# A change to a kernel

A Trainium2 kernel in Tile. Each change is traced through the code before it is run; then its result is given, and at the end why.

## The inputs

From the reference program:

~~~python
D_MODEL = 1024
BATCH = 1
SEQ = 1024
DEPTH = 1
CHUNK = 64
EPS = 1e-6
D_FF = 2816
S5_WIDTH = D_MODEL
S5_GROUP = 16
S5_GROUPS = S5_WIDTH // S5_GROUP
S5_STATE = 64
D_INNER = 2 * D_MODEL
SSD_HEADDIM = 64
SSD_HEADS = D_INNER // SSD_HEADDIM
SSD_GROUPS = 8
SSD_HPG = SSD_HEADS // SSD_GROUPS
SSD_STATE = 128
CONV_K = 4
CONV_DIM = D_INNER + 2 * SSD_GROUPS * SSD_STATE
N_BRANCH = 2
IN_SPLITS = (S5_WIDTH, D_INNER, CONV_DIM, SSD_HEADS, N_BRANCH * D_MODEL)
D_IN = S5_WIDTH + D_INNER + CONV_DIM + SSD_HEADS + N_BRANCH * D_MODEL
kernel_name = "hybrid_s5_ssd_gated_macaron"
~~~

The reference program's inputs, by name, type and shape:

~~~text
x: float32 [1, 1024, 1024]
ffn1_norm: float32 [1, 1024]
ffn1_w_gate: float32 [1, 1024, 2816]
ffn1_w_up: float32 [1, 1024, 2816]
ffn1_w_down: float32 [1, 2816, 1024]
mix_norm: float32 [1, 1024]
w_in: float32 [1, 1024, 9248]
conv_w: float32 [1, 4, 4096]
conv_b: float32 [1, 4096]
s5_A_re: float32 [1, 64, 64]
s5_A_im: float32 [1, 64, 64]
s5_log_dt: float32 [1, 64]
s5_B_re: float32 [1, 64, 64, 16]
s5_B_im: float32 [1, 64, 64, 16]
s5_C_re: float32 [1, 64, 16, 64]
s5_C_im: float32 [1, 64, 16, 64]
s5_D: float32 [1, 1024]
s5_w_glu: float32 [1, 1024, 1024]
s5_b_glu: float32 [1, 1024]
ssd_A_log: float32 [1, 32]
ssd_dt_bias: float32 [1, 32]
ssd_D: float32 [1, 32]
ssd_norm: float32 [1, 2048]
w_proj_s5: float32 [1, 1024, 1024]
w_proj_ssd: float32 [1, 2048, 1024]
b_gate: float32 [1, 2048]
w_out: float32 [1, 1024, 1024]
ffn2_norm: float32 [1, 1024]
ffn2_w_gate: float32 [1, 1024, 2816]
ffn2_w_up: float32 [1, 1024, 2816]
ffn2_w_down: float32 [1, 2816, 1024]
final_norm: float32 [1024]
~~~

## The kernel

This version passes the check below. Parts that the changes do not touch are left out, as marked.

~~~python
from contextlib import ExitStack
import concourse.bass as bass
import concourse.tile as tile
from concourse import mybir
F32 = mybir.dt.float32
F32R = mybir.dt.float32r
I32 = mybir.dt.int32
AF = mybir.ActivationFunctionType
ALU = mybir.AluOpType
PSUM = bass.MemoryType.PSUM
DRAM = bass.MemoryType.DRAM
D = 1024
L = 1024
KT = 8
NH = 2
TW = 512
DFF = 2816
# ... lines 18 to 24 stand in the diff
NCONST, NCP = 528, 272
INV2PI = 0.15915494309189535
PI2A = 6.28125
PI2B = 1.9340515136718750e-3
# ... lines 29 to 33 left out
U0, Z0, XS0, B0, C0, G0 = 0, 8, 24, 40, 48, 56
# ... lines 35 to 39 left out
class Block:
    def __init__(self, tc, I, ctx):
        self.tc, self.nc, self.I, self.ctx = tc, tc.nc, I, ctx
        nc = self.nc
        pool = lambda name, bufs, **kw: ctx.enter_context(tc.tile_pool(name=name, bufs=bufs, reuse_waits="tile", **kw))
# ... lines 45 to 52 stand in the diff
        nc.scalar.dma_start(out=self.consts, in_=I["consts"][:, 0:NCP])
        self.ident = self.consts[:, 0:128]
        self.tri = self.consts[:, 128:256]
        self.mask16 = self.consts[:, 256:272]
        self.ones = cp.tile([128, 128], F32, name="ones")
        nc.gpsimd.memset(self.ones, 1.0)
        self.gains = cp.tile([128, 4 * KT], F32, name="gains")
        nc.scalar.dma_start(out=self.gains, in_=I["gains"])
        self.bgate = cp.tile([128, 16], F32, name="bgate")
        nc.scalar.dma_start(out=self.bgate, in_=I["bgate"])
        self.bglu = cp.tile([128, 8], F32, name="bglu")
        nc.scalar.dma_start(out=self.bglu, in_=I["bglu"])
        for b in (self.bgate, self.bglu):
            nc.vector.tensor_scalar(out=b, in0=b, scalar1=0.5, scalar2=None, op0=ALU.mult)
        self.magic = cp.tile([128, 8], I32, name="magic")
        nc.gpsimd.memset(self.magic, 0x5F3759DF)
    def nm(self, s):
        self.nname += 1
        return f"{s}_{self.nname}"
    def pool(self, name, bufs, **kw):
        return self.tc.tile_pool(name=name, bufs=bufs, reuse_waits="tile", **kw)
    def unit(self, src):
        nc = self.nc
        raw = self.wp.tile([128, 1024], F32, name=self.nm("wraw"), tag="raw", bufs=2)
        nc.sync.dma_start(out=raw, in_=src)
        res = []
        for i in range(2):
            r = raw[:, i * TW:(i + 1) * TW]
            hi = self.wp.tile([128, TW], F32R, name=self.nm("whi"), tag="whi", bufs=3)
            nc.scalar.copy(hi, r)
            lo = self.wp.tile([128, TW], F32R, name=self.nm("wlo"), tag="wlo", bufs=3)
            nc.vector.tensor_tensor(out=lo, in0=r, in1=hi.bitcast(F32), op=ALU.subtract)
            res.append((hi, lo))
        return res
    def mm3(self, ps, whi, wlo, xhi, xlo, first, last):
        t = self.nc.tensor
        t.matmul(ps, lhsT=whi, rhs=xhi, start=first, stop=False)
        t.matmul(ps, lhsT=whi, rhs=xlo, start=False, stop=False)
        t.matmul(ps, lhsT=wlo, rhs=xhi, start=False, stop=last)
    def split(self, src, pool, tag, bufs=None):
        nc = self.nc
        kw = dict(bufs=bufs) if bufs else {}
        hi = pool.tile([128, TW], F32R, name=self.nm(tag + "h"), tag=tag + "h", **kw)
        nc.scalar.copy(hi, src)
        lo = pool.tile([128, TW], F32R, name=self.nm(tag + "l"), tag=tag + "l", **kw)
        nc.vector.tensor_tensor(out=lo, in0=src, in1=hi.bitcast(F32), op=ALU.subtract)
        return hi, lo
    def rstd_bcast(self, sums, n, rbs=None):
# ... lines 101 to 115 left out
        t1, nv = col("nt"), col("nhv")
        nc.vector.tensor_scalar(out=nv, in0=v, scalar1=-0.5, scalar2=None, op0=ALU.mult)
        for _ in range(3):
# ... lines 119 to 128 left out
            rb = rbs[i] if rbs else p.tile([128, TW], F32, name=self.nm("rb"), tag="nrb", bufs=2)
# ... lines 130 to 138 left out
            sq = self.np_.tile([128, TW], F32, name=self.nm("sq"), tag="nsq", bufs=2)
            nc.scalar.activation(sq, x, AF.Square)
            self.tt(sums[0], sums[0], sq, ALU.add, nc.gpsimd)
    def norm(self, x, gidx, rp, by_half=False):
        nc = self.nc
        hs = [[None] * KT for _ in range(NH)]
        ss = [[], []]
        rb = [rp.tile([128, TW], F32, name=self.nm("rbm"), tag="rbm", bufs=2) for _ in range(NH)]
        def one(k, hf):
            gc = self.gains[:, gidx * KT + k:gidx * KT + k + 1]
            hi = self.hp.tile([128, TW], F32R, name=self.nm("hh"), tag="hh", bufs=16)
            nc.scalar.activation(hi, x[k][hf], AF.Copy, scale=gc)
            lo = self.hp.tile([128, TW], F32R, name=self.nm("hl"), tag="hl", bufs=16)
            self.stt(lo, x[k][hf], gc, hi.bitcast(F32), ALU.mult, ALU.subtract)
            hs[hf][k] = (hi, lo)
            self.sumsq(ss[hf], x[k][hf], k)
        if by_half:
            for hf in range(NH):
                for k in range(KT):
                    one(k, hf)
                self.rstd_bcast(ss[hf:hf + 1], D, rb[hf:hf + 1])
        else:
            for k in range(KT):
                for hf in range(NH):
                    one(k, hf)
            self.rstd_bcast(ss, D, rb)
        return hs, rb
    def lin(self, u, h, by_half=False):
        res = [self.psA.tile([128, TW], F32, name=self.nm("ps"), tag="a") for _ in range(NH)]
        for i, hf in [(i, hf) for hf in range(NH) for i in range(2)] if by_half else \
                [(i, hf) for i in range(2) for hf in range(NH)]:
            hi, lo = u[i]
            for k in range(4):
                c = slice(k * 128, (k + 1) * 128)
                kk = 4 * i + k
                self.mm3(res[hf], hi[:, c], lo[:, c], h[hf][kk][0], h[hf][kk][1], kk == 0, kk == KT - 1)
        return res
    def down(self, src, act, by_half=False):
# ... lines 177 to 186 left out
    def wino_prep(self, h, rb, tp, pool, keep=None):
        G, A, S, M = self.nc.gpsimd, ALU.add, ALU.subtract, ALU.mult
        self.ops = {"B11": h[0][:4], "B21": h[0][4:], "B22": h[1][4:], "T4": h[1][:4], "T1": [], "T2": [], "T3": []}
        ops = self.ops
        p2 = [tp.tile([128, TW], F32, name=self.nm("p2"), tag="p2", bufs=2) for _ in range(NH)]
        for hf in range(NH):
# ... lines 193 to 198 left out
                t = tp.tile([128, TW], F32, name=self.nm("tb"), tag=f"tb{i}{hf}", bufs=1 if (i, hf) != (1, 0) else 4)
# ... lines 200 to 228 left out
    def wsplit(self, src):
        hi = self.wp.tile([128, TW], F32R, name=self.nm("whi"), tag="whi", bufs=3)
        self.nc.scalar.copy(hi, src)
        lo = self.wp.tile([128, TW], F32R, name=self.nm("wlo"), tag="wlo", bufs=3)
        self.tt(lo, src, hi.bitcast(F32), ALU.subtract)
        return hi, lo
    def wino(self, src, ops, fp, cbufs=8):
        nc, G = self.nc, self.nc.gpsimd
        A, S = ALU.add, ALU.subtract
        raw = []
        for i in range(2):
            r = self.wp.tile([128, 1024], F32, name=self.nm("wraw"), tag="raw", bufs=2)
            nc.sync.dma_start(out=r, in_=src[i])
            raw += [r[:, 0:TW], r[:, TW:2 * TW]]
        a11, a12, a21, a22 = raw
        s1, s2, s3 = (fp.tile([128, TW], F32, name=self.nm("ws"), tag="ws", bufs=3) for _ in range(3))
        self.tt(s1, a21, a22, A, G)
        self.tt(s2, s1, a11, S, G)
        self.tt(s3, a11, a21, S, G)
        tmp = lambda: fp.tile([128, TW], F32, name=self.nm("ct"), tag="ct", bufs=cbufs)
        def prod(w, b):
            ps = self.psA.tile([128, TW], F32, name=self.nm("pw"), tag="a")
            hi, lo = w
            for k in range(4):
                c = slice(k * 128, (k + 1) * 128)
                self.mm3(ps, hi[:, c], lo[:, c], ops[b][k][0], ops[b][k][1], k == 0, k == 3)
            return ps
# ... lines 256 to 264 stand in the diff
        self.tt(s2, a12, s2, S, G)
# ... lines 266 to 271 stand in the diff
        yield 1, 1, c22
        self.tt(c12, p, c12, A)
        p = prod(self.wsplit(a22), "T4")
        self.tt(c21, c21, p, S)
        yield 1, 0, c21
        p = prod(self.wsplit(s2), "B22")
        self.tt(c12, p, c12, A)
        yield 0, 1, c12
    def silu(self, s, pg, rb):
        self.tt(s, pg, rb, ALU.mult)
        self.nc.scalar.activation(s, s, AF.Silu)
        self.tt(s, s, rb, ALU.mult)
    def ffn_chunk(self, c, x, h, rb, pre, fp, tp, step, w0=None):
        nc = self.nc
        M = ALU.mult
        src = [self.I[pre + s][2 * c:2 * c + 2] for s in ("gate", "up")]
        act = [[None] * 2 for _ in range(NH)]
        for ft in range(2):
# ... lines 290 to 295 left out
            for hf, pu in enumerate(self.lin(self.unit(src[1][ft]), h)):
                self.tt(sil[hf], pu, sil[hf], M)
                act[hf][ft] = self.split(sil[hf], fp, "a", bufs=4)
            step()
        self.ffn_down(c, x, pre, act, step=step)
    def ffn_down(self, c, x, pre, act, final=False, step=None):
        for m, hf, ps in self.down(self.I[pre + "down"][2 * c:2 * c + 2], act, final):
            self.stt(x[m][hf], ps, 0.5, x[m][hf], ALU.mult, ALU.add)
            if step and m % 2 and hf:
                step()
    def ffn_wino(self, chunks, x, rb, pre, fp, tp):
        nc = self.nc
        M = ALU.mult
        gate, up = self.I[pre + "gate"], self.I[pre + "up"]
        prev = None
# ... lines 311 to 323 stand in the diff
        self.ffn_down(c, x, pre, prev, pre == "f2")
    def ffn(self, x, h, rb, pre, nplain, after, side=None, w0=None):
        NC = NF // 2
        with self.pool("f" + pre, 1) as fp:
            if side:
                with self.pool("s5a", 1) as pa, self.pool("s5b", 1) as pb, self.pool("fs" + pre, 1) as ps:
                    gen = side(pa, pb)
                    for c in range(nplain - 1):
                        self.ffn_chunk(c, x, h, rb, pre, fp, ps, lambda: next(gen, None), w0 if c == 0 else None)
                    for _ in gen:
                        pass
            with self.pool("wt" + pre, 1) as wt:
                with self.pool("ft" + pre, 1) as ps, self.pool("tb" + pre, 1) as tb:
                    gen = self.wino_prep(h, rb, tb, wt)
                    next(gen)
                    self.ffn_chunk(nplain - 1, x, h, rb, pre, fp, ps, lambda: next(gen, None))
                with self.pool("wx" + pre, 1) as wx:
                    self.ffn_wino(range(nplain, NC), x, rb, pre, fp, wx)
                with self.pool("na" + pre, 1) as self.np_:
                    return after()
    def ts(self, out, x, s1, op0, s2=None, op1=None, eng=None):
        kw = dict(op1=op1) if op1 is not None else {}
        (eng or self.nc.vector).tensor_scalar(out=out, in0=x, scalar1=s1, scalar2=s2, op0=op0, **kw)
    def tt(self, out, a, b, op, eng=None):
        (eng or self.nc.vector).tensor_tensor(out=out, in0=a, in1=b, op=op)
    def stt(self, out, a, s, b, op0, op1):
        self.nc.vector.scalar_tensor_tensor(out=out, in0=a, scalar=s, in1=b, op0=op0, op1=op1)
    def exp(self, tmp, out, x):
        M, A, S = ALU.mult, ALU.add, ALU.subtract
# ... lines 353 to 367 left out
        self.stt(q, q, 1.0, bi.bitcast(F32), A, M)
        self.ts(bi, k, 127.0, A, 8388608.0, M)
        self.tt(out, q, bi.bitcast(F32), M)
    def mix_consts(self, cp):
        nc, I = self.nc, self.I
        self.convw = cp.tile([128, 160], F32, name="convw")
        nc.sync.dma_start(out=self.convw, in_=I["convw"])
        self.ssdn = cp.tile([128, 16], F32, name="ssdn")
        nc.sync.dma_start(out=self.ssdn, in_=I["ssdn"])
        self.dhead = cp.tile([128, 16], F32, name="dhead")
        nc.sync.dma_start(out=self.dhead, in_=I["dhead"])
        nc.vector.tensor_scalar(out=self.dhead, in0=self.dhead, scalar1=0.5, scalar2=None, op0=ALU.mult)
        cm = cp.tile([128, 5, 256], F32, name="cm")
        nc.sync.dma_start(out=cm, in_=self.cmD)
# ... lines 382 to 390 stand in the diff
        nc.scalar.copy(whi, wd)
        wlo = self.wp.tile([128, TW], F32R, name="wdtl", tag="wlo", bufs=3)[:, 0:256]
        self.tt(wlo, wd, whi.bitcast(F32), ALU.subtract)
        dtT = []
        for hf in range(NH):
            ps = self.psA.tile([128, TW], F32, name=self.nm("psdt"), tag="a")
# ... lines 397 to 410 stand in the diff
        nc.scalar.dma_start(out=cc, in_=I["consts"][:, NCP:NCONST])
        tric, suf = cc[:, 0:128], cc[:, 128:256]
        pt = self.psB.tile([128, TW], F32, name=self.nm("pt"), tag="b")
        for c in range(NCH):
            nc.tensor.transpose(pt[:, c * 32:(c + 1) * 32], dtT[c // 4][0:32, (c % 4) * 128:(c % 4 + 1) * 128],
                                self.ident[0:32, 0:32])
        v = tmp("dtv", n)
        r3 = lambda a: a.rearrange("p (c h) -> p c h", h=32)
        self.tt(r3(v), r3(pt[:, 0:n]), bc(par[:, 0:32], NCH, 1), A)
        e = tmp("spe", n + 32)
        self.ts(e[:, 0:n], v, -1.0, M)
        self.tt(e[:, 0:n], e[:, 0:n], v, ALU.min)
        nc.vector.tensor_copy(e[:, n:n + 32], par[:, 32:64])
        self.exp(tmp, e, e)
# ... lines 425 to 452 left out
        at = tmp("acT", 256)
        nc.scalar.copy(at, pa[:, 0:256])
        self.acD = self.dr.tile([NCH * NG, 512], F32, name="acD")
# ... lines 456 to 458 left out
        dec3 = cp.tile([128, 3 * n], F32, name="dec3")
        nc.scalar.copy(dec3[:, 0:2 * n], pc)
        nc.scalar.copy(dec3[:, 2 * n:3 * n], pd[:, 0:n])
        self.ea, self.dec, self.de = (dec3[:, i * n:(i + 1) * n] for i in range(3))
        self.exp(tmp, dec3[:, 0:2 * n], dec3[:, 0:2 * n])
        self.exp(tmp, self.de, self.de)
        self.ts(self.ea, self.ea, 0.5, M)
        self.cmD = self.dr.tile([128, 5, n], F32, name="cmD")
# ... lines 467 to 499 stand in the diff
        M, A, S = ALU.mult, ALU.add, ALU.subtract
        st = None
        for c in range(NCH):
            hf, o = c // 4, (c % 4) * 128
            sl = slice(o, o + 128)
# ... lines 505 to 511 stand in the diff
            nc.scalar.activation(e, e, AF.Exp, scale=-1.0)
            T = self.psB.tile([128, TW], F32, name=self.nm("T"), tag="b")
            pe.matmul(T[:, 384:512], lhsT=Bt[:, sl], rhs=Ct[:, sl], start=True, stop=True)
            pe.transpose(T[:, 0:128], x0[:, sl], self.ident)
            pe.transpose(T[:, 128:256], x1[:, sl], self.ident)
            pe.transpose(T[:, 256:384], Bt[:, sl], self.ident)
            cb = sp.tile([128, 128], F32, name=self.nm("cb"), tag="cb", bufs=2)
            self.stt(cb, T[:, 384:512], 0.25, self.tri, M, M)
            xdt = sp.tile([128, 256], F32, name=self.nm("xdt"), tag="xdt", bufs=2)
            self.tt(h4(xdt), h4(T[:, 0:256]), bc(self.dth[:, col], 64, 2), M)
            self.tt(h4(e), h4(e), bc(cb, 4, 1), M)
            Y = self.psB.tile([128, TW], F32, name=self.nm("Y"), tag="b")
            for hh in range(4):
                q = slice(hh * 64, (hh + 1) * 64)
# ... lines 526 to 553 left out
    def ssd_z(self, g):
        out = [[None] * 2 for _ in range(NH)]
        for hf in range(NH):
            for i in range(2):
                z = self.spB.tile([128, TW], F32, name=self.nm("z"), tag="z", bufs=4)
                self.nc.sync.dma_start(out=z, in_=self.zD[2 * g + i, hf])
                out[hf][i] = z
        return out
    def ssd_y(self, g, z, xb, sp):
        nc = self.nc
        M, A, S = ALU.mult, ALU.add, ALU.subtract
        out = [[None] * 2 for _ in range(NH)]
        for hf in range(NH):
            for i in range(2):
                ft = 2 * g + i
# ... lines 569 to 575 stand in the diff
                nc.scalar.activation(hi, zz, AF.Copy, scale=gcol)
                lo = self.spB.tile([128, TW], F32R, name=self.nm("yl"), tag="yl", bufs=4)
                self.stt(lo, zz, gcol, hi.bitcast(F32), M, S)
                out[hf][i] = (hi, lo)
        return out
    def ssd_proj(self, g, y, acc, ap):
        nc = self.nc
        for m, hf, ps in self.down(self.I["w_pssd"][2 * g:2 * g + 2], y):
            if g == 0:
                acc[m][hf] = ap.tile([128, TW], F32, name=self.nm("acc"), tag="acc")
# ... lines 586 to 607 stand in the diff
        for v in shape[1:]:
            n *= v
        names = "abc"[:len(shape) - 1]
        def tmp():
            t = p.tile([128, n], F32, name=self.nm(tag), tag=tag, bufs=3)
            if len(names) == 1:
                return t
            pat = "p (" + " ".join(names) + ") -> p " + " ".join(names)
            return t.rearrange(pat, **{c: v for c, v in zip(names, shape[1:])})
        t1, t2, t3 = tmp(), tmp(), tmp()
        self.tt(t1, ai, bi, M, eng)
        self.tt(t2, ar, br, M, eng)
        self.tt(t3, ar, bi, M, eng)
        t4 = tmp()
# ... lines 622 to 628 left out
    def s5_params(self, p, p2):
        nc, I, pe = self.nc, self.I, self.nc.tensor
        M, A, S = ALU.mult, ALU.add, ALU.subtract
        G = nc.gpsimd
# ... lines 633 to 636 left out
        dt, mag, th, k, r = col("s5dt"), col("s5mag"), col("s5th"), col("s5k"), col("s5r")
        tmp = lambda nme, n, dt=F32: p.tile([128, 32], dt, name=self.nm(nme), tag=nme, bufs=1)
# ... lines 639 to 706 left out
        for _ in range(3):
# ... lines 708 to 752 left out
            wt = p2.tile([128, 2, 512], F32, name=self.nm("wt"), tag="wt", bufs=1)
# ... lines 754 to 767 left out
        prev = None
        for ft in range(9):
# ... lines 770 to 772 left out
            prev = cur
    def s5_load(self, ft, p):
        nc = self.nc
        win = p.tile([128, 2, 512], F32, name=self.nm("win"), tag="win", bufs=1)
        nc.sync.dma_start(out=win, in_=self.winD[ft])
        K = p.tile([128, 8, 128], F32, name=self.nm("K"), tag="K", bufs=1)
        src = self.kD[ft].rearrange("(g m) c -> m g c", m=16)
        for j in range(8):
            nc.sync.dma_start(out=K[16 * j:16 * j + 16], in_=src[:, :, 128 - 16 * j:256 - 16 * j])
        wo = self.wo
        for g2 in range(2):
            nc.sync.dma_start(out=wo[64 * g2:64 * g2 + 64, :, :, 128 * g2:128 * g2 + 128],
                                in_=self.woD[ft, 64 * g2:64 * g2 + 64])
        E = p.tile([128, 2, 512], F32, name=self.nm("E"), tag="E", bufs=1)
        nc.sync.dma_start(out=E, in_=self.eD[ft])
        uT = p.tile([128, L], F32, name=self.nm("uT"), tag="uT", bufs=1)
        nc.sync.dma_start(out=uT, in_=self.uD[ft])
        return win, K, wo, E, uT
# ... lines 791 to 799 left out
    def s5_scan(self, ft, recs, p):
        nc, pe = self.nc, self.nc.tensor
        M, A, S = ALU.mult, ALU.add, ALU.subtract
        win, K, wo, E, uT = recs
        us = uT.rearrange("p (c j) -> p j c", j=8)
        uc = p.tile([128, L], F32, name=self.nm("uc"), tag="uc", bufs=2)
        for b in range(2):
            ps = self.psB.tile([128, TW], F32, name=self.nm("pu"), tag="b")
            for j in range(4):
# ... lines 809 to 814 stand in the diff
            for g in range(4):
# ... lines 816 to 821 stand in the diff
            for q in range(4):
                for g2 in range(2):
                    pe.matmul(ps[64 * g2:64 * g2 + 64, q * 128:(q + 1) * 128],
                              lhsT=win[:, i, q * 128 + 64 * g2:q * 128 + 64 * g2 + 64], rhs=U[:, 2 * q + g2, :],
                              start=True, stop=True)
            sin.append(ps)
        tl = lambda: p.tile([128, TW], F32, name=self.nm("s5t"), tag="s5t", bufs=S5T)
        Er, Ei = E[:, 0], E[:, 1]
        pr, t1, pi, t2 = tl(), tl(), tl(), tl()
        self.tt(pr, Er, sin[0], M)
        self.tt(t2, Ei, sin[0], M)
        self.tt(t1, Ei, sin[1], M)
        self.tt(pi, Er, sin[1], M)
        self.tt(pr, pr, t1, A, nc.gpsimd)
# ... lines 836 to 838 left out
        self.tt(q3(m8), bc(self.mask01, 4, 1), bc(self.m8[:, 4 * ft:4 * ft + 4], 128, 2), M, nc.gpsimd)
# ... lines 840 to 843 left out
        for i in range(2):
            s = p.tile([128, TW], F32, name=self.nm("sp"), tag="s5s", bufs=2)
            nc.gpsimd.memset(q3(s)[:, :, 0:1], 0.0)
            sp_.append(s)
        x1, x2 = tl(), tl()
        self.tt(x1, Er, qr, M)
        self.tt(x2, Ei, qi, M)
        self.tt(q3(sp_[0])[:, :, 1:128], q3(x1)[:, :, 0:127], q3(x2)[:, :, 0:127], S, nc.gpsimd)
        x3, x4 = tl(), tl()
# ... lines 853 to 858 stand in the diff
            for qq in range(2):
                q = 2 * b + qq
                for i in range(2):
                    pe.matmul(ps[:, qq * 256:qq * 256 + 256], lhsT=sp_[i][:, q * 128:(q + 1) * 128], rhs=wo[:, i, q, :],
                              start=(i == 0), stop=False)
                for g2 in range(2):
                    g = 2 * q + g2
                    pe.matmul(ps[:, qq * 256 + g2 * 128:qq * 256 + g2 * 128 + 128], lhsT=U[:, g, :], rhs=K[:, g, :],
# ... lines 867 to 872 stand in the diff
            for j in range(4):
                pe.transpose(ps[:, j * 128:(j + 1) * 128], yc[:, (4 * b + j) * 128:(4 * b + j + 1) * 128], self.ident)
# ... lines 875 to 881 stand in the diff
        rb = self.rb
        keep = self.dr.tile([4, 2, 128, TW], F32, name="keepD")
# ... lines 884 to 973 stand in the diff
    def block(self, out):
        nc, I = self.nc, self.I
        def xtiles(p, src):
            x = [[p.tile([128, TW], F32, name=self.nm("x"), tag=f"x{m}{hf}") for hf in range(NH)] for m in range(KT)]
            for hf in range(NH):
                for m in range(KT):
                    nc.sync.dma_start(out=x[m][hf], in_=src[m, hf])
            return x
        self.dr = self.ctx.enter_context(self.tc.tile_pool(name="dr", bufs=1, space=DRAM))
# ... lines 983 to 1013 stand in the diff
                        self.tt(x[m][hf], ps, x[m][hf], ALU.add)
                h, rb = self.norm(x, 2, rbp)
        self.ffn(x, h, rb, "f2", NPL2, lambda: self.last_norm(x, out))
    def last_norm(self, x, out):
        nc, G = self.nc, self.nc.gpsimd
        for hf in range(NH):
            ss = []
            on_pool = (0, 2, 4, 5, 6) if hf == 0 else (1, 4)
            gain = lambda m: self.gains[:, 3 * KT + m:3 * KT + m + 1]
            for m in range(KT):
                self.sumsq(ss, x[m][hf], m)
                if m in on_pool:
                    nc.scalar.activation(x[m][hf], x[m][hf], AF.Copy, scale=gain(m))
            with self.tc.high_priority(200):
                rb = self.rstd_bcast([ss], D)[0]
# ... lines 1029 to 1064 left out
    after, upto = i[:, None] > 63, i[:, None] <= i[None, :]
# ... lines 1066 to 1111 left out
~~~

## The check

Each version is built for the chip and then run in the instruction-level simulator with its race detector on. The run must end, and the outputs must be finite and agree with the reference within bounds. A version can fail by a data race, a semaphore race, a deadlock, NaN or inf, wrong values, a read of memory that it has not written, or a refusal by the build. The simulator fills memory that was never written with NaN and refuses most reads of bytes that still belong to an earlier tile. Tile gives a tile its slot at its first write; tiles of one tag take their slots in the order in which the code first writes them, while other ready work may be reordered; a deadlock over slots is found when the kernel is built.

## Change 1, to the kernel above

~~~diff
--- before.py
+++ after.py
@@ -18,7 +18,12 @@
 NF = DFF // 128
 EPS = 1e-6
 NG = 8
-UPLAIN = 4
+UPLAIN = 6
+STH = 1
+HELD = 4
+DTJOB = 4
+DTPRI = 800
+FILL = 1, 1, 5, 1
 S5T = 5
 NPL1, NPL2 = 6, 1
 NCH = 8
@@ -45,8 +50,8 @@
         self.cp = pool("cp", 1)
         self.wp = pool("wp", 2)
         self.hp = None
-        self.psA = pool("psA", 5, space=PSUM)
-        self.psB = pool("psB", 3, space=PSUM)
+        self.psA = pool("psA", 4, space=PSUM)
+        self.psB = pool("psB", 4, space=PSUM)
         self.nname = 0
         cp = self.cp
         self.consts = cp.tile([128, NCP], F32, name="consts")
@@ -256,9 +261,11 @@
         p = prod(self.wsplit(a11), "B11")
         c11 = tmp()
         nc.scalar.copy(c11, p)
+        yield None
         p = prod(self.wsplit(s2), "T2")
         c12 = tmp()
         self.tt(c12, p, c11, A)
+        yield None
         p = prod(self.wsplit(a12), "B21")
         self.tt(c11, p, c11, A)
         yield 0, 0, c11
@@ -266,6 +273,7 @@
         p = prod(self.wsplit(s3), "T3")
         c21 = tmp()
         self.tt(c21, p, c12, A)
+        yield None
         p = prod(self.wsplit(s1), "T1")
         c22 = tmp()
         self.tt(c22, p, c21, A)
@@ -311,13 +319,13 @@
         for c in chunks:
             u = slice(2 * c, 2 * c + 2)
             sil = {}
-            for ft, hf, s in self.wino(gate[u], self.ops, tp):
+            for ft, hf, s in filter(None, self.wino(gate[u], self.ops, tp)):
                 self.silu(s, s, rb[hf])
                 sil[ft, hf] = s
             if prev:
                 self.ffn_down(c - 1, x, pre, prev)
             prev = [[None] * 2 for _ in range(NH)]
-            for ft, hf, p in self.wino(up[u], self.ops, tp):
+            for ft, hf, p in filter(None, self.wino(up[u], self.ops, tp)):
                 s = sil[ft, hf]
                 self.tt(s, p, s, M)
                 prev[hf][ft] = self.split(s, fp, "a", bufs=4)
@@ -382,9 +390,6 @@
         self.dth, self.acum, self.ea, self.dec, self.de = (cm[:, i] for i in range(5))
     def ssd_dt_in(self, h, rb, tp):
         nc, I = self.nc, self.I
-        size = lambda nme: 512 if nme in ("dtT", "et", "ek", "eq", "eb") else 288 if nme == "spe" else 256
-        self.tmp = lambda nme, n=512, dt=F32: tp.tile([128, size(nme)], dt, name=self.nm(nme), tag=nme,
-                                                      bufs=2 if nme == "dtT" else 1)[:, 0:n]
         wd = self.wp.tile([128, 2 * TW], F32, name="wdt", tag="raw", bufs=2)[:, 0:256]
         nc.sync.dma_start(out=wd, in_=I["wdt"])
         whi = self.wp.tile([128, TW], F32R, name="wdth", tag="whi", bufs=3)[:, 0:256]
@@ -397,14 +402,19 @@
             for k in range(KT):
                 c = slice(k * 32, (k + 1) * 32)
                 self.mm3(ps[0:32, :], whi[:, c], wlo[:, c], h[hf][k][0], h[hf][k][1], k == 0, k == KT - 1)
-            dtT.append(self.tmp("dtT"))
-            self.tt(dtT[hf][0:32, :], ps[0:32, :], rb[hf][0:32, :], ALU.mult)
-        return dtT
-    def ssd_dt(self, dtT, cp):
+            t = tp.tile([32, TW], F32, name=self.nm("dtT"), tag="ue", bufs=2)
+            self.tt(t, ps[0:32, :], rb[hf][0:32, :], ALU.mult)
+            nc.sync.dma_start(out=self.dtD[hf], in_=t)
+    def ssd_dt(self, cp):
         nc, I = self.nc, self.I
         M, A, S = ALU.mult, ALU.add, ALU.subtract
         n = NCH * 32
-        tmp = self.tmp
+        size = lambda nme: 512 if nme in ("dtT", "et", "ek", "eq", "eb") else 288 if nme == "spe" else 256
+        self.tmp = tmp = lambda nme, n=512, dt=F32: cp.tile([128, size(nme)], dt, name=self.nm(nme), tag=nme,
+                                                            bufs=2 if nme == "dtT" else 1)[:, 0:n]
+        dtT = [tmp("dtT") for _ in range(NH)]
+        for hf in range(NH):
+            nc.sync.dma_start(out=dtT[hf][0:32, :], in_=self.dtD[hf])
         par = tmp("dtpar", 64)
         nc.scalar.dma_start(out=par, in_=I["dtpar"])
         cc = tmp("dtconst", 256)
@@ -467,33 +477,50 @@
         for i, t in enumerate((self.dth, self.acum)):
             nc.sync.dma_start(out=self.cmD[:, i], in_=t)
         nc.sync.dma_start(out=self.cmD[:, 2:5], in_=dec3.rearrange("p (a b) -> p a b", a=3))
+    def ssd_conv(self, g, key, hf, src, prev, sp, tail=False):
+        nc = self.nc
+        M, A = ALU.mult, ALU.add
+        t = {"x0": 2 * g, "x1": 2 * g + 1, "B": 16 + g, "C": 24 + g}[key]
+        cw = [self.convw[:, t * 5 + i:t * 5 + i + 1] for i in range(5)]
+        xp = sp.tile([128, TW + 3], F32, name=self.nm("xp"), tag="xp", bufs=2)
+        if hf == 0:
+            nc.gpsimd.memset(xp[:, 0:3], 0.0)
+        else:
+            nc.scalar.copy(xp[:, 0:3], prev)
+        self.tt(xp[:, 3:TW + 3], src, self.rb[hf], M)
+        v = sp.tile([128, TW], F32, name=self.nm("xbc"), tag="xbc" + key, bufs=4 if key[0] == "x" else 3)
+        nc.scalar.activation(v, xp[:, 3:TW + 3], AF.Identity, scale=cw[3], bias=cw[4])
+        for i in range(3):
+            self.stt(v, xp[:, i:i + TW], cw[i], v, M, A)
+        th = sp.tile([128, TW], F32, name=self.nm("th"), tag="th", bufs=STH)
+        nc.scalar.activation(th, v, AF.Tanh, scale=0.5)
+        self.stt(v, th, 1.0, v, A, M)
+        if hf == 0 and tail:
+            prev = sp.tile([128, 3], F32, name=self.nm("tail"), tag="tail", bufs=2)
+            nc.scalar.copy(prev, xp[:, TW:TW + 3])
+            return v, prev
+        return v, xp[:, TW:TW + 3]
     def ssd_in(self, g, h, sp):
-        nc = self.nc
-        M, A = ALU.mult, ALU.add
         out = {}
-        for key, u, t in (("x0", XS0 + 2 * g, 2 * g), ("x1", XS0 + 2 * g + 1, 2 * g + 1), ("B", B0 + g, 16 + g),
-                          ("C", C0 + g, 24 + g)):
+        for key, u in (("x0", XS0 + 2 * g), ("x1", XS0 + 2 * g + 1), ("B", B0 + g), ("C", C0 + g)):
             w = self.unit(self.I["w_in"][u])
-            cw = [self.convw[:, t * 5 + i:t * 5 + i + 1] for i in range(5)]
-            prev = None
-            res = []
+            xp, res = None, []
             for hf, ps in enumerate(self.lin(w, h)):
-                xp = sp.tile([128, TW + 3], F32, name=self.nm("xp"), tag="xp", bufs=2)
-                if hf == 0:
-                    nc.gpsimd.memset(xp[:, 0:3], 0.0)
-                else:
-                    nc.scalar.copy(xp[:, 0:3], prev[:, TW:TW + 3])
-                self.tt(xp[:, 3:TW + 3], ps, self.rb[hf], M)
-                prev = xp
-                v = sp.tile([128, TW], F32, name=self.nm("xbc"), tag="xbc" + key, bufs=4 if key[0] == "x" else 3)
-                self.ts(v, xp[:, 3:TW + 3], cw[3], M, cw[4], A)
-                for i in range(3):
-                    self.stt(v, xp[:, i:i + TW], cw[i], v, M, A)
-                th = sp.tile([128, TW], F32, name=self.nm("th"), tag="th", bufs=2)
-                nc.scalar.activation(th, v, AF.Tanh, scale=0.5)
-                self.stt(v, th, 1.0, v, A, M)
+                v, xp = self.ssd_conv(g, key, hf, ps, xp, sp)
                 res.append(v)
             out[key] = res
+        return out
+    def ssd_in_wino(self, g, sp, wx, cbufs):
+        w = self.I["w_in"]
+        out = {}
+        for keys, u in ((("x0", "x1"), (XS0 + 2 * g, XS0 + 2 * g + 1)), (("B", "C"), (B0 + g, C0 + g))):
+            got, prev = {}, {}
+            for i, hf, c in filter(None, self.wino([w[j] for j in u], self.ops, wx, cbufs)):
+                got[i, hf] = c
+                for q in range(NH):
+                    if (i, q) in got and len(out.get(keys[i], [])) == q:
+                        v, prev[i] = self.ssd_conv(g, keys[i], q, got[i, q], prev.get(i), sp, True)
+                        out.setdefault(keys[i], []).append(v)
         return out
     def ssd_scan(self, g, xb, sp):
         nc, pe = self.nc, self.nc.tensor
@@ -505,7 +532,7 @@
             x0, x1, Bt, Ct = (xb[k][hf] for k in ("x0", "x1", "B", "C"))
             col = slice(c * 32 + 4 * g, c * 32 + 4 * g + 4)
             h4 = lambda a: a.rearrange("p (h i) -> p h i", h=4)
-            e = self.spB.tile([128, 512], F32, name=self.nm("e"), tag="e", bufs=3)
+            e = sp.tile([128, 512], F32, name=self.nm("e"), tag="e", bufs=2)
             nc.sync.dma_start(out=e, in_=self.acD[c * NG + g:c * NG + g + 1, :].to_broadcast([128, 512]))
             self.tt(h4(e), bc(self.acum[:, col], 128, 2), h4(e), S, eng=nc.gpsimd)
             nc.scalar.activation(e, e, AF.Relu)
@@ -569,7 +596,7 @@
                 gcol = self.ssdn[:, ft:ft + 1]
                 zz = z[hf][i]
                 self.stt(zz, zz, 0.5, xb["x%d" % i][hf], M, M)
-                sq = sp.tile([128, TW], F32, name=self.nm("sq"), tag="th", bufs=2)
+                sq = sp.tile([128, TW], F32, name=self.nm("sq"), tag="th", bufs=STH)
                 nc.scalar.activation(sq, zz, AF.Square)
                 self.tt(self.sss[hf], self.sss[hf], sq, A, eng=nc.gpsimd)
                 hi = self.spB.tile([128, TW], F32R, name=self.nm("yh"), tag="yh", bufs=4)
@@ -586,22 +613,25 @@
                 nc.scalar.copy(acc[m][hf], ps)
             else:
                 self.tt(acc[m][hf], ps, acc[m][hf], ALU.add)
-    def ssd(self, h, acc, sp, ap, cp):
+    def ssd(self, h, xb, acc, sp, ap):
         nc = self.nc
         self.sss = []
         for hf in range(NH):
             s = ap.tile([128, TW], F32, name=f"sss{hf}", bufs=1)
             nc.gpsimd.memset(s, 0.0)
             self.sss.append(s)
-        xb = self.ssd_in(0, h, sp)
         for g in range(NG):
             z = self.ssd_z(g)
-            nxt = self.ssd_in(g + 1, h, sp) if g + 1 < NG else None
-            with self.tc.high_priority(2000):
-                self.ssd_scan(g, xb, sp)
+            nxt = self.ssd_in(g + 1, h, sp) if g + 1 < NG else self.glu(sp)
+            if g:
+                with self.tc.high_priority(2000):
+                    self.ssd_scan(g, xb, sp)
             y = self.ssd_y(g, z, xb, sp)
+            if g == NG - 1:
+                out = self.glu_out(sp)
             self.ssd_proj(g, y, acc, ap)
             xb = nxt
+        return out
     def cmul(self, p, outr, outi, ar, ai, br, bi, shape, eng=None, tag="cm", neg=False):
         M, A, S = ALU.mult, ALU.add, ALU.subtract
         n = 1
@@ -809,6 +839,7 @@
                 pe.transpose(ps[:, j * 128:(j + 1) * 128], us[:, 4 * b + j, :], self.ident)
             nc.scalar.copy(uc.rearrange("c (g j m) -> c j g m", g=8, j=8)[:, 4 * b:4 * b + 4],
                            ps.rearrange("c (j g m) -> c j g m", j=4, g=8))
+        yield FILL[0]
         U = p.tile([128, 8, 128], F32, name=self.nm("U"), tag="U", bufs=1)
         for b in range(2):
             ps = self.psB.tile([128, TW], F32, name=self.nm("pv"), tag="b")
@@ -816,6 +847,7 @@
                 gg = 4 * b + g
                 pe.transpose(ps[:, g * 128:(g + 1) * 128], uc[:, gg * 128:(gg + 1) * 128], self.ident)
             nc.scalar.copy(U[:, 4 * b:4 * b + 4, :].rearrange("p g c -> p (g c)"), ps)
+        yield FILL[1]
         sin = []
         for i in range(2):
             ps = self.psB.tile([128, TW], F32, name=self.nm("psi"), tag="b")
@@ -853,6 +885,7 @@
         self.tt(x3, Er, qi, M)
         self.tt(x4, Ei, qr, M)
         self.tt(q3(sp_[1])[:, :, 1:128], q3(x3)[:, :, 0:127], q3(x4)[:, :, 0:127], A, nc.gpsimd)
+        yield FILL[2]
         yc = p.tile([128, L], F32, name=self.nm("yc"), tag="uc", bufs=2)
         for b in range(2):
             ps = self.psB.tile([128, TW], F32, name=self.nm("py"), tag="b")
@@ -867,6 +900,7 @@
                               start=False, stop=(g2 == 1))
             nc.scalar.copy(yc.rearrange("c (j g m) -> c g j m", g=8, j=8)[:, 4 * b:4 * b + 4],
                            ps.rearrange("c (g j m) -> c g j m", g=4, j=8))
+        yield FILL[3]
         gt = p.tile([128, L], F32, name=self.nm("gt"), tag="uc", bufs=2)
         for b in range(2):
             ps = self.psB.tile([128, TW], F32, name=self.nm("pg"), tag="b")
@@ -875,7 +909,7 @@
             nc.scalar.activation(gt.rearrange("p (c j) -> p j c", j=8)[:, 4 * b:4 * b + 4, :],
                                  ps.rearrange("p (j c) -> p j c", j=4), AF.Gelu_apprx_tanh)
         nc.scalar.dma_start(out=self.gD[ft], in_=gt)
-    def pre_phase(self, h):
+    def pre_phase(self, h, ctx, ctx2):
         nc, I = self.nc, self.I
         M, A = ALU.mult, ALU.add
         w = I["w_in"]
@@ -884,90 +918,122 @@
         self.uD = self.dr.tile([8, 128, L], F32, name="uD")
         self.zD = self.dr.tile([16, NH, 128, TW], F32, name="zD")
         self.thD = self.dr.tile([16, NH, 128, TW], F32, name="thD")
-        with self.pool("dtp", 1, side="right") as dtp:
-            self.ssd_dt(self.ssd_dt_in(h, rb, dtp), dtp)
-        with self.pool("wtm", 1) as wt:
-            with self.pool("tbm", 1) as tb, self.pool("ftm", 1) as fp:
-                gen = self.wino_prep(h, rb, tb, wt, keep)
-                next(gen)
-                for u in range(UPLAIN):
-                    for hf, ps in enumerate(self.lin(self.unit(w[U0 + u]), h)):
-                        t = fp.tile([128, TW], F32, name=self.nm("ue"), tag="ue", bufs=2)
-                        self.tt(t, ps, rb[hf], M)
-                        nc.sync.dma_start(out=self.uD[u, :, hf * TW:(hf + 1) * TW], in_=t)
-                    next(gen, None)
-            with self.pool("wxm", 1) as wx, self.pool("s5m", 1, side="right") as p:
+        self.dtD = self.dr.tile([NH, 32, TW], F32, name="dtD")
+        wt = ctx.enter_context(self.pool("wtm", 1))
+        with self.pool("tbm", 1) as tb, self.pool("ftm", 1) as fp:
+            self.ssd_dt_in(h, rb, fp)
+            gen = self.wino_prep(h, rb, tb, wt, keep)
+            for u in range(UPLAIN):
+                if u >= UPLAIN - 4:
+                    next(gen)
+                for hf, ps in enumerate(self.lin(self.unit(w[U0 + u]), h)):
+                    t = fp.tile([128, TW], F32, name=self.nm("ue"), tag="ue", bufs=2)
+                    self.tt(t, ps, rb[hf], M)
+                    nc.sync.dma_start(out=self.uD[u, :, hf * TW:(hf + 1) * TW], in_=t)
+            for _ in gen:
+                pass
+        def job(wx, kind, u, cbufs):
+            u0 = {"u": U0, "z": Z0, "g": G0}[kind] + u
+            for res in self.wino(w[u0:u0 + 2], self.ops, wx, cbufs):
+                if res is None:
+                    yield
+                    continue
+                i, hf, c = res
+                self.tt(c, c, rb[hf], M)
+                if kind == "u":
+                    nc.sync.dma_start(out=self.uD[u + i, :, hf * TW:(hf + 1) * TW], in_=c)
+                elif kind == "z":
+                    th = wx.tile([128, TW], F32, name=self.nm("th"), tag="th", bufs=1)
+                    nc.scalar.activation(th, c, AF.Tanh, scale=0.5)
+                    self.stt(c, th, 1.0, c, A, M)
+                    nc.sync.dma_start(out=self.zD[u + i, hf], in_=c)
+                else:
+                    nc.scalar.activation(c, c, AF.Tanh, scale=0.5, bias=self.bgate[:, u + i:u + i + 1])
+                    nc.scalar.dma_start(out=self.thD[u + i, hf], in_=c)
+                yield
+        jobs = [("u", i) for i in range(UPLAIN, 8, 2)] + [("z", i) for i in range(0, 16, 2)] + \
+            [("g", i) for i in range(0, 16, 2)]
+        held = [jobs.pop() for _ in range(HELD)]
+        with self.pool("wxm", 1) as wx:
+            n = DTJOB
+            fill = (None for j in jobs for _ in job(wx, *j, 5))
+            for _ in range(7 * n):
+                next(fill)
+            with self.pool("dtp", 1, side="right") as dtp, self.tc.high_priority(DTPRI):
+                self.ssd_dt(dtp)
+            with self.pool("s5m", 1, side="right") as p:
                 self.s5_consts(p)
-                jobs = [("u", i) for i in range(UPLAIN, 8, 2)] + [("z", i) for i in range(0, 16, 2)] + \
-                    [("g", i) for i in range(0, 16, 2)]
-                def job(kind, u):
-                    u0 = {"u": U0, "z": Z0, "g": G0}[kind] + u
-                    for i, hf, c in self.wino(w[u0:u0 + 2], self.ops, wx, 5):
-                        self.tt(c, c, rb[hf], M)
-                        if kind == "u":
-                            nc.sync.dma_start(out=self.uD[u + i, :, hf * TW:(hf + 1) * TW], in_=c)
-                        elif kind == "z":
-                            th = wx.tile([128, TW], F32, name=self.nm("th"), tag="th", bufs=1)
-                            nc.scalar.activation(th, c, AF.Tanh, scale=0.5)
-                            self.stt(c, th, 1.0, c, A, M)
-                            nc.sync.dma_start(out=self.zD[u + i, hf], in_=c)
-                        else:
-                            nc.scalar.activation(c, c, AF.Tanh, scale=0.5, bias=self.bgate[:, u + i:u + i + 1])
-                            nc.scalar.dma_start(out=self.thD[u + i, hf], in_=c)
-                n = 0
-                for ft in range(8):
-                    recs = self.s5_load(ft, p)
-                    with self.tc.high_priority(3000):
-                        self.s5_scan(ft, recs, p)
-                    while n * 8 < (ft + 1) * len(jobs):
-                        job(*jobs[n])
-                        n += 1
+                scan = (n for ft in range(8) for n in self.s5_scan(ft, self.s5_load(ft, p), p))
+                with self.tc.manual_schedule(engines={mybir.EngineType.PE}):
+                    for n in scan:
+                        for _ in range(n):
+                            next(fill, None)
+            for _ in fill:
+                pass
+        cm = ctx2.enter_context(self.pool("cm", 1, side="right"))
+        self.mix_consts(cm)
+        sp = ctx2.enter_context(self.pool("sp", 2, side="right"))
+        with self.pool("wxn", 1) as wx:
+            xb = self.ssd_in_wino(0, sp, wx, 4)
+            with self.tc.high_priority(2000):
+                self.ssd_scan(0, xb, sp)
+            for j in held:
+                for _ in job(wx, *j, 4):
+                    pass
         for k in range(4):
             for j in range(2):
                 nc.gpsimd.dma_start(out=h[1][k][j], in_=keep[k, j])
-    def glu(self, p, yp):
+        return xb, sp
+    def glu(self, p):
         nc = self.nc
         M, A, S = ALU.mult, ALU.add, ALU.subtract
         g = [[None] * KT for _ in range(NH)]
         for k in range(KT):
-            raw = p.tile([128, L], F32, name=self.nm("graw"), tag="graw", bufs=2)
+            raw = self.wp.tile([128, L], F32, name=self.nm("graw"), tag="raw", bufs=2)
             nc.sync.dma_start(out=raw, in_=self.gD[k])
             for hf in range(NH):
                 g[hf][k] = self.split(raw[:, hf * TW:(hf + 1) * TW], self.hp, "h")
-        y = [[None] * KT for _ in range(NH)]
+        self.yD = self.dr.tile([KT, 128, L], F32, name="yD")
         for m in range(KT):
             w = self.unit(self.I["w_glu"][m])
             for hf, ps in enumerate(self.lin(w, g)):
-                th = p.tile([128, TW], F32, name=self.nm("gl"), tag="gl", bufs=2)
+                th = p.tile([128, TW], F32, name=self.nm("gl"), tag="xbcx0", bufs=4)
                 nc.scalar.activation(th, ps, AF.Tanh, scale=0.5, bias=self.bglu[:, m:m + 1])
-                gg = p.tile([128, TW], F32, name=self.nm("gg"), tag="gg", bufs=2)
+                gg = p.tile([128, TW], F32, name=self.nm("gg"), tag="xbcx1", bufs=4)
                 self.tt(gg, g[hf][m][0].bitcast(F32), g[hf][m][1].bitcast(F32), A, nc.gpsimd)
                 self.stt(th, th, 1.0, gg, A, M)
-                hi = yp.tile([128, TW], F32R, name=self.nm("ysh"), tag="ysh", bufs=16)
-                nc.scalar.activation(hi, th, AF.Copy, scale=0.5)
-                lo = yp.tile([128, TW], F32R, name=self.nm("ysl"), tag="ysl", bufs=16)
-                self.stt(lo, th, 0.5, hi.bitcast(F32), M, S)
-                y[hf][m] = (hi, lo)
+                nc.sync.dma_start(out=self.yD[m, :, hf * TW:(hf + 1) * TW], in_=th)
+    def glu_out(self, p):
+        M, S = ALU.mult, ALU.subtract
+        y = [[None] * KT for _ in range(NH)]
+        for k in range(KT):
+            for hf in range(NH):
+                r = p.tile([128, TW], F32, name=self.nm("yraw"), tag=("xbcB", "xbcC")[hf], bufs=3)
+                self.nc.sync.dma_start(out=r, in_=self.yD[k, :, hf * TW:(hf + 1) * TW])
+                hi = self.hp.tile([128, TW], F32R, name=self.nm("ysh"), tag="hh")
+                self.nc.scalar.activation(hi, r, AF.Copy, scale=0.5)
+                lo = self.hp.tile([128, TW], F32R, name=self.nm("ysl"), tag="hl")
+                self.stt(lo, r, 0.5, hi.bitcast(F32), M, S)
+                y[hf][k] = (hi, lo)
         return y
-    def merge(self, y, acc, p):
+    def merge(self, y, acc, p, mp, ap):
         nc = self.nc
         M, A, S = ALU.mult, ALU.add, ALU.subtract
         out = [[None] * KT for _ in range(NH)]
         for m in range(KT):
             w = self.unit(self.I["w_ps5"][m])
             for hf, ps in enumerate(self.lin(w, y)):
-                t = p.tile([128, TW], F32, name=self.nm("mt"), tag="gl", bufs=2)
+                t, t1 = (p.tile([128, TW], F32, name=self.nm("mt"), tag="mt%d" % i, bufs=3) for i in range(2))
                 nc.sync.dma_start(out=t, in_=self.thD[m, hf])
+                nc.sync.dma_start(out=t1, in_=self.thD[8 + m, hf])
                 self.stt(t, t, 1.0, ps, A, M)
                 a = acc[m][hf]
-                t1 = p.tile([128, TW], F32, name=self.nm("mt"), tag="gg", bufs=2)
-                nc.sync.dma_start(out=t1, in_=self.thD[8 + m, hf])
                 self.tt(a, a, self.sss[hf], M)
                 self.stt(a, t1, 1.0, a, A, M)
                 self.tt(t, t, a, A, nc.gpsimd)
-                hi = self.hp.tile([128, TW], F32R, name=self.nm("mh"), tag="hh")
+                hi = ap.tile([128, TW], F32R, name=self.nm("mh"), tag="acc")
                 nc.scalar.activation(hi, t, AF.Copy, scale=0.5)
-                lo = self.hp.tile([128, TW], F32R, name=self.nm("ml"), tag="hl")
+                lo = mp.tile([128, TW], F32R, name=self.nm("ml"), tag="ml", bufs=16)
                 self.stt(lo, t, 0.5, hi.bitcast(F32), M, S)
                 out[hf][m] = (hi, lo)
         return out
@@ -983,31 +1049,31 @@
         xD = self.dr.tile([KT, NH, 128, TW], F32, name="xD")
         self.gD = self.dr.tile([KT, 128, L], F32, name="gD")
         rbp = self.ctx.enter_context(self.pool("rbp", 1))
-        with self.pool("hp", 16) as self.hp:
-            with self.pool("x1", 1, side="right") as xp:
-                w0 = self.unit(I["f1gate"][0])
-                x = xtiles(xp, I["x"])
-                with self.pool("n1", 1) as self.np_:
-                    h, rb = self.norm(x, 0, rbp, by_half=True)
-                h, self.rb = self.ffn(x, h, rb, "f1", NPL1, lambda: self.norm(x, 1, rbp), self.s5_params, w0)
-                for m in range(KT):
-                    for hf in range(NH):
-                        nc.scalar.dma_start(out=xD[m, hf], in_=x[m][hf])
-            self.pre_phase(h)
-            with self.pool("acc", 16) as ap:
-                acc = [[None] * NH for _ in range(KT)]
-                with self.pool("cm", 1) as cm:
-                    self.mix_consts(cm)
-                    with self.pool("sp", 2) as sp, self.pool("spB", 2, side="right") as self.spB:
-                        self.ssd(h, acc, sp, ap, cm)
-                    with self.pool("nrm", 1) as self.np_:
-                        self.rstd_bcast([[s] for s in self.sss], 2 * D, self.sss)
-                with self.pool("yp", 16) as yp, self.pool("gp", 2) as gp:
-                    y = self.glu(gp, yp)
-                    mg = self.merge(y, acc, gp)
+        self.hp = self.ctx.enter_context(self.pool("hp", 16))
+        with self.pool("x1", 1, side="right") as xp:
+            w0 = self.unit(I["f1gate"][0])
+            x = xtiles(xp, I["x"])
+            with self.pool("n1", 1) as self.np_:
+                h, rb = self.norm(x, 0, rbp, by_half=True)
+            h, self.rb = self.ffn(x, h, rb, "f1", NPL1, lambda: self.norm(x, 1, rbp), self.s5_params, w0)
+            for m in range(KT):
+                for hf in range(NH):
+                    nc.scalar.dma_start(out=xD[m, hf], in_=x[m][hf])
+        acc = [[None] * NH for _ in range(KT)]
+        with ExitStack() as mid:
+            with ExitStack() as side:
+                with ExitStack() as ctx:
+                    xb, sp = self.pre_phase(h, ctx, side)
+                ap = mid.enter_context(self.pool("acc", 16))
+                with self.pool("spB", 2) as self.spB:
+                    y = self.ssd(h, xb, acc, sp, ap)
             f2 = self.ctx.enter_context(self.pool("f2", 1, side="right"))
+            with self.pool("nrm", 1) as self.np_:
+                self.rstd_bcast([[s] for s in self.sss], 2 * D, self.sss)
+            mp = mid.enter_context(self.pool("mp", 16, side="right"))
+            with self.pool("gp", 2) as gp:
+                mg = self.merge(y, acc, gp, mp, ap)
             x = xtiles(f2, xD)
-            self.hp = f2
             with self.pool("n3", 1) as self.np_:
                 for m in range(KT):
                     for hf, ps in enumerate(self.lin(self.unit(I["w_out"][m]), mg)):
~~~

### Trace

1. The diff in order.
- Constants: `UPLAIN` 4→6, plus `STH`, `HELD`, `DTJOB`, `DTPRI`, `FILL`. PSUM pools go from 5+3 to 4+4.
- `wino` gains three `yield None`; `ffn_wino` filters them.
- dt rows go through DRAM `dtD`. `ssd_conv` is split out, with a `tail` tag. `ssd_in_wino` is new.
- Scan tile `e` moves from `spB` (3) to `sp` (2). `th` goes to 1 buffer.
- `ssd` takes `xb` and calls `glu`/`glu_out`.
- `s5_scan` becomes a generator. `pre_phase` interleaves it with jobs.
- `glu` spills to `yD`. `merge` writes into tags `acc` and `ml`. `block` reorders the pools.

2. PSUM: 4+4 tiles of 512 fp32 make 8 banks of 2 KiB, the Trainium skill's PSUM total. `lin` holds two `a` tiles and `wino` one at a time. In `s5_scan`, `sin` holds two `b` tiles. Four of each suffice.

3. Does a `yield None` break a consumer? `filter(None, ...)` keeps `(0, 0, c11)`, because a non-empty tuple is truthy. `job` tests `res is None`. `ssd_in_wino` filters too. All printed callers are covered.

4. Does `wino_prep` now overwrite `h` before a plain product reads it? Before, one `next` preceded u=0, then one followed each unit: 1, 2, 3, 4 advances before u=0..3 and a fifth afterwards. Now u=0 and 1 run with none, and u=2, 3, 4, 5 see 1, 2, 3, 4; the remainder runs after the loop. The last four units have the old alignment. `ssd_dt_in` runs before `gen` starts, so it reads plain `h`. `self.ops` exists from the first `next`, before any job.

5. dt path: `t` is `[32, TW]` in tag `ue`, two buffers, written whole and sent to `dtD[hf]`. `ssd_dt` loads `dtT[hf][0:32, :]`, and the transposes read only `[0:32]`. The reading DMA is a tracked dependency on the writing one. No unwritten rows are read.

6. Job counts: `jobs` holds 1 u, 8 z and 8 g, so 17. Four pops take g=14, 12, 10, 8, leaving 13. One `wino` yields None, None, (0,0), None, (1,1), (1,0), (0,1): 7. The first 28 advances run u=6, z=0, z=2, z=4, whose final write is emitted before the 28th yield. Thus `uD[6]` and `uD[7]` exist before `s5_load(6)`. There remain 91-28=63 advances against 8·(1+1+5+1)=64; `next(fill, None)` absorbs the last. The held jobs write `thD[8..15]`, which `merge` reads as `8 + m`.

7. Can fixed PE order deadlock? Each `prod` is a whole accumulation group, with no yield inside it. `s5_scan` yields after the evacuating copies of `pu`, `pv`, `py`, and after `sin` is consumed. `s5_load(ft)` is evaluated just before its scan, so its single-buffer tiles follow the previous scan's readers in program order. Job tiles follow code order: four `ct` of 5, and `raw` two of two, released by that wino's own reads. Every slot's releasing instruction precedes its taker in the fixed order. What `manual_schedule` does internally is not printed.

8. `ssd_in_wino` by hand, with `ct` at 4. (0,0): `out["x0"]` is empty, so conv for q=0, saving tail A. (1,1): q=0 is absent, and q=1 needs length 1 but finds 0, so `c22` waits. (1,0): q=0 runs with tail B, then q=1 runs with length 1 and reads B. (0,1): q=1 reads A. Two tails are live at most. The held `c22` makes three live tiles: c12, c21, c22, with c11 done. The next wino's `c11` takes a slot whose reader is already emitted. Both halves come out in order.

9. Conv values: `AF.Identity` with scale `cw[3]` and bias `cw[4]` is scale·x+bias, which matches the removed `ts`; the Trainium skill's ScalarE page allows per-partition operands for both. The carried columns `xp[:, TW:TW+3]` equal the old `prev[:, TW:TW + 3]`.

10. Does `th` with one buffer close a cycle? For B half 1, `v` may wait for the scan to free one of three `xbcB` slots. Its `th` is written only after `v`; `ssd_y`'s `sq` comes after that. The printed scan uses no `th` and takes `e` from its own tag, so it can advance and free B. With `STH = 1` each `th` frees at its own `stt`. No cycle.

11. `glu` inside g=7: its `xbcx0` tiles find xb6's two slots freed by `ssd_y(6)`, while xb7 keeps two; neither `ssd_scan(7)` nor `ssd_y(7)` needs `glu`. Its `hh`/`hl` splits need `h` released: the last reader is `ssd_in(7)`, emitted in g=6. `glu_out` takes `hh` after `glu`'s readers, and `xbcB`/`xbcC` after scan 7. `yD` is written for every m and half before it is read. `glu` returning None only becomes an unused `xb`.

12. T4 restore: the `keep` DMA into `h[1][k][j]` is emitted after the held jobs and before `ssd_in(1)`. Tracked WAR on the tiles orders it behind the T4 products.

13. `merge`: `hi` takes tag `acc`, all 16 of which are live. For each (m, hf), `a` is last read by `tt(t, t, a)`, and `hi` is written afterwards from `t`. So the k-th `hi` needs one freed accumulator, already freed. `lo` has 16 buffers in `mp`. `y` stays in `hp` until the last `lin`; `norm(x, 2)` takes those slots later.

14. Pool nesting. Left: hp, wt, wxm, wxn, then acc, spB, nrm, gp. Right: dtp, s5m, then cm under sp, then f2 under mp. Each closes last-in first-out. At scan 0 `self.spB` is not yet set; the printed scan lines no longer use it, and lines 526 to 553 are left out.

15. Space at `xtiles(f2, xD)` and `merge`: hp 64 KiB, acc with `sss` 36, mp 32, gp 12, f2 32, wp 20, rbp 4, cp 1.8. That is about 202 of the skill's approximate 208. The ssd phase shrinks by 4 KiB in `e` and `th`. The wxn phase includes left-out tiles, so its total cannot be formed.

16. Weighing: no fault is established. The riskiest new access is the fixed PE order over scan and jobs, closed by the yields falling after evacuation and each slot's release preceding its taker. The residual doubts are the wxn space total and the unseen scan lines. The forecast is a pass.

Verdict before the run: it passes the check (chance of passing: 77 in 100).

### Result

The version passed the check.

## Why change 1 passed

A near version deadlocked:

~~~text
DeadlockException: Deadlock detected!
Tile e_2412_11342 (needed by I-11343, InstDMACopy from kernel.py::526) is waiting for a slot of tag 'e' of pool 'sp' (bufs=2); all of that tag's slots are held by e_2392_11271, e_2402_11305.
Tile xp_2341_11045 (needed by I-11047, InstTensorTensor from kernel.py::350) is waiting for a slot of tag 'xp' of pool 'sp' (bufs=2); all of that tag's slots are held by xp_2324_10965, xp_2338_11034.
Tile ct_2372_11180 (needed by I-11181, InstTensorTensor from kernel.py::350) is waiting for a slot of tag 'ct' of pool 'wxn' (bufs=4); all of that tag's slots are held by ct_2320_10945, ct_2334_11013, ct_2358_11112, ct_2362_11131.
[cut]
~~~

From that version to this one (the hunks that bear on the fault; 16 others are left out):

~~~diff
--- before.py
+++ after.py
@@ -472,5 +478,5 @@
             nc.sync.dma_start(out=self.cmD[:, i], in_=t)
         nc.sync.dma_start(out=self.cmD[:, 2:5], in_=dec3.rearrange("p (a b) -> p a b", a=3))
-    def ssd_conv(self, g, key, hf, src, prev, sp):
+    def ssd_conv(self, g, key, hf, src, prev, sp, tail=False):
         nc = self.nc
         M, A = ALU.mult, ALU.add
@@ -481,8 +487,8 @@
             nc.gpsimd.memset(xp[:, 0:3], 0.0)
         else:
-            nc.scalar.copy(xp[:, 0:3], prev[:, TW:TW + 3])
+            nc.scalar.copy(xp[:, 0:3], prev)
         self.tt(xp[:, 3:TW + 3], src, self.rb[hf], M)
         v = sp.tile([128, TW], F32, name=self.nm("xbc"), tag="xbc" + key, bufs=4 if key[0] == "x" else 3)
-        self.ts(v, xp[:, 3:TW + 3], cw[3], M, cw[4], A)
+        nc.scalar.activation(v, xp[:, 3:TW + 3], AF.Identity, scale=cw[3], bias=cw[4])
         for i in range(3):
             self.stt(v, xp[:, i:i + TW], cw[i], v, M, A)
@@ -490,5 +496,9 @@
         nc.scalar.activation(th, v, AF.Tanh, scale=0.5)
         self.stt(v, th, 1.0, v, A, M)
-        return v, xp
+        if hf == 0 and tail:
+            prev = sp.tile([128, 3], F32, name=self.nm("tail"), tag="tail", bufs=2)
+            nc.scalar.copy(prev, xp[:, TW:TW + 3])
+            return v, prev
+        return v, xp[:, TW:TW + 3]
     def ssd_in(self, g, h, sp):
         out = {}
@@ -506,9 +516,9 @@
         for keys, u in ((("x0", "x1"), (XS0 + 2 * g, XS0 + 2 * g + 1)), (("B", "C"), (B0 + g, C0 + g))):
             got, prev = {}, {}
-            for i, hf, c in self.wino([w[j] for j in u], self.ops, wx, cbufs):
+            for i, hf, c in filter(None, self.wino([w[j] for j in u], self.ops, wx, cbufs)):
                 got[i, hf] = c
                 for q in range(NH):
                     if (i, q) in got and len(out.get(keys[i], [])) == q:
-                        v, prev[i] = self.ssd_conv(g, keys[i], q, got[i, q], prev.get(i), sp)
+                        v, prev[i] = self.ssd_conv(g, keys[i], q, got[i, q], prev.get(i), sp, True)
                         out.setdefault(keys[i], []).append(v)
         return out
~~~

The place most likely to break is `ssd_in_wino(0, ...)`, because `wino` yields the quarters as (0,0), (1,1), (1,0), (0,1). Half 1 of the first key therefore comes last, and its carry must last through both convolutions of the second key.

In the near version `ssd_conv` returned the whole `xp`, and half 1 read `prev[:, TW:TW + 3]`. The first key's half-0 `xp` then held one of the two `xp` slots until (0,1). At (1,0) the second key's half 0 took the other slot, and its half 1 needed a third while its own predecessor still had to supply three columns. The message shows this: `xp_2341` waits while `xp_2324` and `xp_2338` hold both slots. The `ct` and `e` waits are likely backed up behind it, since the message was cut.

Here the call passes `True`. `nc.scalar.copy(prev, xp[:, TW:TW + 3])` moves the carry into tag `tail`, and half 1 copies from that. Each half-0 `xp` is thus free after its own convolution and tail copy, so (1,0) finds a slot. At most two tails are live, matching `bufs=2`. The deciding rule is that a slot returns only after the tile's last access, read or write; here it is a read. Code and message together show it.

On a chip. No chip run of this version is shown, and a pass in the simulator leaves that open.

The trace in hindsight. The forecast was right. Step 8 decided it: it ran the quarter order by hand, found that x0 half 1 reads tail A last, and counted at most two live tails and three live `ct` tiles. It never counted the two `xp` slots, the tag that deadlocked in the near version, nor said that the tail copy frees them. Step 16 named the fixed PE order as the riskiest access instead.

The recount gives 13 jobs of 7 advances, 28 and 63 around the dt work, and 201.8 KiB at `merge`. The pass settles the doubts on the wxn space, the unseen scan lines and `manual_schedule` for this build. Steps 7, 14 and 16 touched left-out or unprinted code and said so.

To carry over. When a generator delivers pieces out of order and a tile is kept as a carry for a later piece, count the slots of that tile's tag at the widest point of the delivery order, and check whether a small copy releases the large tile first.
